# A change to a kernel

A Trainium2 kernel in Tile. Each change is traced through the code before it is run; then its result is given, and at the end why.

## The inputs

From the reference program:

~~~python
D_MODEL = 1024
BATCH = 1
SEQ = 512
DEPTH = 2
CHUNK = 64
NORM_EPS = 1e-6
FFN_HALF = 0.5
D_FF = 2816
A_HEAD_DIM = 64
A_WIDTH = D_MODEL // 2
A_HEADS = A_WIDTH // A_HEAD_DIM
W_LORA = 64
A_LORA = 64
G_LORA = 128
GN_EPS = 64e-5
A_PROJ = 3 * A_WIDTH + W_LORA + A_LORA + G_LORA
A_SPLITS = (A_WIDTH, 2 * A_WIDTH, 3 * A_WIDTH, 3 * A_WIDTH + W_LORA,
            3 * A_WIDTH + W_LORA + A_LORA)
B_WIDTH = D_MODEL // 2
B_BLOCKS = 8
B_BLOCK_DIM = B_WIDTH // B_BLOCKS
CONV_WIDTH = 4
LRU_C = 8.0
IN_PROJ = A_PROJ + 2 * B_WIDTH
C_HEAD_DIM = 64
C_HEADS = D_MODEL // C_HEAD_DIM
C_WIDTH = C_HEADS * C_HEAD_DIM
Q_BLOCK = 128
HEAD_DIM = 64
A_GROUPS = 4
A_WIDTH_2 = A_GROUPS * HEAD_DIM
A_CHUNK = 128
B_HEADS = 4
B_WIDTH_2 = B_HEADS * HEAD_DIM
RET_CHUNK = 128
ROPE_BASE = 10000.0
C_HEADS_2 = 8
C_KV_HEADS = 2
C_WIDTH_2 = C_HEADS_2 * HEAD_DIM
C_KV_WIDTH = C_KV_HEADS * HEAD_DIM
CMP_BLOCK = 32
CMP_STRIDE = 16
SEL_BLOCK = 64
N_SEL = 8
WINDOW = 512
CONV_WIDTH_2 = 3
def setup_inputs(seed=0):
    out = dict(first_inputs(seed))
    for name, value in second_inputs(seed + 1).items():
        if name != "x":
            out[name + "_2"] = value
    return out
def setup_inputs(seed=0):
    import zlib
    import numpy as np
    out = dict(_drawn_inputs(seed))
    spreads = {}
    factors = {'l0_k_k': 3.532, 'l0_gate_a_b': 8.0, 'l0_gate_x_b': 8.0}
    for name, (base, spread) in spreads.items():
        noise = np.random.default_rng([zlib.crc32(name.encode()), seed]).standard_normal(out[name].shape)
        drawn = base * np.exp(spread * noise) if base else spread * noise
        out[name] = __import__('jax').numpy.asarray(drawn.astype(out[name].dtype))
    for name, factor in factors.items():
        out[name] = (out[name] * factor).astype(out[name].dtype)
    return out
~~~

## The kernel

This version passes the check below. Parts that the changes do not touch are left out, as marked.

~~~python
from contextlib import ExitStack
import numpy as np
import concourse.bass as bass
import concourse.tile as tile
from concourse import mybir
from concourse._compat import with_exitstack
F32 = mybir.dt.float32
F32R = mybir.dt.float32r
AF = mybir.ActivationFunctionType
ALU = mybir.AluOpType
ADD, SUB, MUL, MAX, MIN = ALU.add, ALU.subtract, ALU.mult, ALU.max, ALU.min
P = 128
T = 512
D = 1024
DFF = 2816
# ... lines 16 to 20 left out
HALVES = (slice(0, 256), slice(256, 512))
FULL = slice(0, T)
# ... lines 23 to 55 left out
def hybrid_tables():
# ... lines 57 to 69 left out
    dec = [np.where(diff >= 0, np.exp(g * np.maximum(diff, 0)), 0.0) for g in lg]
# ... lines 71 to 75 left out
    tab = np.concatenate([cos, sin] + dec + [zeta] + xi + [perm, neg]
# ... lines 77 to 83 left out
class Net:
# ... lines 85 to 87 left out
        self.psum = ctx.enter_context(tc.tile_pool(name="ps", bufs=8, space=bass.MemoryType.PSUM))
# ... lines 89 to 94 left out
    def A(self, dt=F32):
        return self.pool.tile([P, T], dt, name=self.name("a"), tag="A", bufs=A_BUFS)
# ... lines 97 to 101 left out
    def PS(self):
        return self.psum.tile([P, T], F32, name=self.name("p"), tag="ps", bufs=8)
# ... lines 104 to 108 left out
    def tt(self, out, a, b, op):
        self.nc.vector.tensor_tensor(out, a, b, op=op)
    def stt(self, out, a, s, b, op0, op1):
        self.nc.vector.scalar_tensor_tensor(out, a, s, b, op0=op0, op1=op1)
    def ts(self, out, a, s1, op0, s2=None, op1=None):
        if op1 is None:
            self.nc.vector.tensor_scalar(out, a, s1, None, op0=op0)
        else:
            self.nc.vector.tensor_scalar(out, a, s1, s2, op0=op0, op1=op1)
    def mm(self, out, lhsT, rhs, start=True, stop=True, skip=False):
        self.nc.tensor.matmul(out, lhsT, rhs, start=start, stop=stop, skip_group_check=skip)
    def split(self, src):
        hi, lo = self.A(F32R), self.A(F32R)
        self.nc.scalar.copy(hi, src)
# ... lines 123 to 135 left out
    def load_cols(self, entries):
# ... lines 137 to 150 left out
        total = sum(n for _, n in groups)
        dst = self.pool.tile([P, total], F32, name=self.name("cols"))
        work, base = [], 0
        for parts, n in groups:
# ... lines 155 to 157 left out
            work.append(lambda parts=parts, n=n, base=base: self.fill_cols(dst, parts, n, base))
            base += n
        return work
    def fill_cols(self, dst, parts, n, base):
        st = self.pool.tile([P, P], F32, name=self.name("cst"), tag="cst", bufs=4)
        for name, ap, lo, take, at in parts:
            self.nc.sync.dma_start(st[at:at + take, :], ap[lo:lo + take, :])
        ps = self.PS()
        self.nc.tensor.transpose(ps[:, :n], st[:n, :], self.const("ident")[:n, :n])
        self.nc.vector.tensor_copy(dst[:, base:base + n], ps[:, :n])
        for name, ap, lo, take, at in parts:
            if name.endswith("_post_g") and "ffn" in name:
                g = dst[:, base + at:base + at + take]
                self.ts(g, g, 0.5, MUL)
# ... lines 172 to 174 left out
    def weave(self, *gens):
        todo = [[0.0, i, 1.0 / n, x] for i, (x, n) in enumerate(gens)]
# ... lines 177 to 181 left out
    def wsplit(self, w, k0, nk, segs, rows=None, pairs=False):
        ncols = sum(n for _, n in segs)
# ... lines 184 to 187 left out
        for c0, n in segs:
            if rows is None:
# ... lines 190 to 192 left out
            else:
                for ps, src in rows(w, k0, nk, c0, n):
# ... lines 195 to 197 left out
        if pairs:
            for g in range(2):
                src = raw[:, :m].rearrange("p (k g r d) -> p g k r d", g=2, r=4, d=64)[:, g]
                dst = [z[:, :m].rearrange("p (k r g d) -> p g k r d", g=2, r=4, d=64)[:, g] for z in (hi, lo)]
                self.nc.scalar.copy(dst[0], src)
                self.tt(dst[1], src, dst[0].bitcast(F32), SUB)
        else:
            self.nc.scalar.copy(hi[:, :m], raw[:, :m])
# ... lines 206 to 212 left out
    def chunks(self, w, segs, kt, kc=4, rows=None, pairs=False, start=0):
        for k0 in range(start, kt, kc):
            nk = min(kc, kt - k0)
            parts = [self.wsplit(w, k0, nk, [seg], rows, pairs) for seg in segs]
# ... lines 217 to 219 left out
    def all_chunks(self, *args, **kw):
        return [x for part in self.chunks(*args, **kw) for x in part]
# ... lines 222 to 227 left out
    def gemm_steps(self, w, segs, rhs, kc=4, begun=None, **kw):
        kt = len(rhs)
        psl, k0 = begun or ([None for _, n in segs for _ in range(n // P)], 0)
        for part in self.chunks(w, segs, kt, kc, start=k0, **kw):
            for n in range(len(psl)):
                for k, tiles in part:
                    if k == 0:
                        psl[n] = self.PS()
                    self.three(psl[n], tiles[n], rhs[k], FULL, k == 0, k == kt - 1)
                    yield
        yield psl
    def advance(self, gen, n):
        for _ in range(n):
# ... lines 241 to 243 left out
    def begin(self, w, segs, rhs, out, kc=4, **kw):
        psl = [self.PS() for _, n in segs for _ in range(n // P)]
        out.append((psl, len(rhs)))
        for part in self.chunks(w, segs, len(rhs), kc, **kw):
            for n, ps in enumerate(psl):
                for k, tiles in part:
                    self.three(ps, tiles[n], rhs[k], FULL, k == 0, False)
                yield
    def by_halves(self, w, segs, rhs, **kw):
        kt = len(rhs)
        ws = list(self.all_chunks(w, segs, kt, **kw))
        for sl in HALVES:
            psl = [self.PS() for _ in ws[0][1]]
            for k, tiles in ws:
                for ps, wt in zip(psl, tiles):
                    self.three(ps[:, :256], wt, rhs[k], sl, k == 0, k == kt - 1)
                    yield
            yield sl, psl
    def opening(self, start, rhs):
# ... lines 263 to 265 left out
        psl = [self.PS() for _ in ws[0][1]]
# ... lines 267 to 272 left out
    def gemm_tok(self, w, segs, rhs):
        kt = len(rhs)
        ncols = sum(n for _, n in segs)
        psl = [self.PS() for _ in range(NTT)]
        kc = 1024 // ncols
        for k0 in range(0, kt, kc):
            nk = min(kc, kt - k0)
            hi, lo = self.wsplit(w, k0, nk, segs)
            for j in range(NTT):
                js = slice(j * P, (j + 1) * P)
                for k in range(nk):
                    xh, xl = rhs[k0 + k]
                    first, last = (k0 + k == 0), (k0 + k == kt - 1)
# ... lines 286 to 291 left out
    def tok_pair(self, ws, rhs, jj):
        ps = self.PS()
        for k in range(KD):
            hi, lo = ws[k // 4]
            xh, xl = rhs[k]
            for u in range(2):
                js = slice((2 * jj + u) * P, (2 * jj + u + 1) * P)
                us = slice(u * 256, u * 256 + 256)
# ... lines 300 to 304 left out
    def column_tile(self, w, c0, rhs, every=4):
        ps = self.PS()
        for part in self.chunks(w, [(c0, P)], KD, kc=8):
            for k, (tile_,) in part:
# ... lines 309 to 311 left out
    def token_sums(self, accs, ps):
        n = 0
        for parts in accs:
            for j in range(parts[0].shape[1] // P):
                for i, acc in enumerate(parts):
# ... lines 317 to 323 left out
    def rstd(self, parts, eps, ps):
        ps = self.token_sums([parts], ps)
        v = self.S(4)[:, :ps.shape[1]]
        self.ts(v, ps, eps, ADD)
# ... lines 328 to 336 left out
        ps = ps[:, :dg.shape[1]]
# ... lines 338 to 347 left out
    def load_x(self, x):
        self.x = []
        rows = []
        for j in range(NTT):
# ... lines 352 to 354 left out
            rows.append(h)
        for k in range(KD):
            ps = self.PS()
            for j in range(NTT):
                self.nc.tensor.transpose(ps[:, j * P:(j + 1) * P],
                                         rows[j][k // 4][:, (k % 4) * P:(k % 4 + 1) * P],
                                         self.const("ident"))
            xt = self.A()
            (self.nc.scalar.copy if k % 2 else self.nc.vector.tensor_copy)(xt, ps)
            self.x.append(xt)
    def stats_steps(self):
# ... lines 366 to 368 left out
        ps = self.PS()
        r = self.rstd([acc], 1e-6, ps)
        self.columns = r
        dg = self.diagonal(r)
        yield
        R = self.A()
        self.nc.scalar.copy(R, self.spread(dg, ps))
        yield r, R
    def feed_gain(self, gname):
        def feed(k, sl, hi, lo):
            g = self.col(gname, k)
            self.act(hi[:, sl], self.x[k][:, sl], AF.Identity, scale=g)
            self.stt(lo[:, sl], self.x[k][:, sl], g, hi.bitcast(F32)[:, sl], MUL, SUB)
        return feed
    def feed_mod(self, l, o):
        def feed(k, sl, hi, lo):
            h = self.A()[:, sl]
            self.ts(h, self.x[k][:, sl], self.col(f"mod{l}", o + 8 + k), MUL, self.col(f"mod{l}", o + k), ADD)
            self.nc.scalar.copy(hi[:, sl], h)
            self.tt(lo[:, sl], h, hi.bitcast(F32)[:, sl], SUB)
        return feed
    def feed_all(self, feed):
        rhs = [(self.A(F32R), self.A(F32R)) for _ in range(KD)]
# ... lines 392 to 394 left out
    def postnorm(self, w, rhs, gname, feed, start, rows=None, begun=()):
# ... lines 396 to 398 left out
        for b in range(0, full, 2):
            done = begun[b // 2] if b // 2 < len(begun) else None
            for i, ps in enumerate(self.gemm(w, [(b * P, min(2, full - b) * P)], rhs, rows=rows, begun=done)):
                acc = self.accumulate(acc, ps)
                y = self.A()
                self.ts(y, ps, self.col(gname, b + i), MUL)
                ys.append(y)
        ys += [self.A() for _ in range(nl)]
        nxt = []
        last = self.by_halves(w, [(full * P, nl * P)], rhs, kc=8 // nl, rows=rows)
        first = self.opening(start, nxt)
        def statistics(sl, psl):
            part = acc[:, sl]
            for i, ps in enumerate(psl):
                sq = self.A()[:, sl]
                self.act(sq, ps[:, :256], AF.Square)
                self.tt(sq, part, sq, ADD)
                part = sq
                self.ts(ys[full + i][:, sl], ps[:, :256], self.col(gname, full + i), MUL)
            yield
            dg = self.diagonal(self.rstd([part], 1e-6, psl[0]))
# ... lines 420 to 430 left out
    def tail(self, last, first, statistics, operands):
        def along(work, sl, psl):
            steps = statistics(sl, psl)
            next(steps)
            self.advance(work, 4)
            next(steps)
            self.advance(work, 7)
# ... lines 438 to 442 left out
        R = along(first, sl, psl)
# ... lines 444 to 448 left out
    def hidden(self, w, rhs, psl, evacuate, between=None):
        steps = [(0, 2), (2, 1), (3, 1)] + [(b, 2) for b in range(4, KF, 2)]
        hid, last = [], []
        for b, n in steps:
            if b:
                work = self.gemm_steps(w, [(b * P, n * P), (DFF + b * P, n * P)], rhs, kc=8 // n)
                if b == 3 and between:
                    self.advance(work, 6)
                    next(between)
                    hid += evacuate(*last.pop(0))
                psl = self.complete(work)
# ... lines 460 to 484 left out
    def head_rsqrt(self, sqs, ones, value, op):
        n = len(sqs)
        ps = self.PS()
        for j in range(NTT):
            for p in range(n):
                o = (j * n + p) * 2
                self.mm(ps[:, o:o + 2], sqs[p][:, j * P:(j + 1) * P], self.const(ones))
        v, r = self.S(32), self.S(32)
        self.ts(v[:, :8 * n], ps[:, :8 * n], value, op)
        self.nc.gpsimd.tensor_tensor(r[:, :8 * n], v[:, :8 * n], self.const("mhalf")[:, :8 * n], op=ALU.pow)
        yield
        es = []
        for p in range(n):
            e = self.A()
            self.nc.vector.tensor_copy(
                e.rearrange("p (j h d) -> p j h d", j=NTT, h=2),
                r[:, :8 * n].rearrange("p (j q h) -> p q j h", j=NTT, q=n)[:, p].unsqueeze(3).to_broadcast([P, NTT, 2, 64]))
            es.append(e)
        yield
        out = []
        for p in range(n):
            ps = self.PS()
            for j in range(NTT):
                self.nc.tensor.transpose(ps[:, j * P:(j + 1) * P], es[p][:, j * P:(j + 1) * P], self.const("ident"))
            out.append(ps)
        return out
    def mixer0(self, rhs, psl, feed, start):
        nc, t = self.nc, self.t
        L = "l0_"
        w_in = t[L + "w_in"]
        tab = [self.A() for _ in range(2)]
        for i in range(2):
            nc.sync.dma_start(tab[i], t["rwkv_tab"][:, i * T:(i + 1) * T])
        mask = [tab[i // 8][:, i % 8 * 64:i % 8 * 64 + 64] for i in range(10)]
        strict, eye, level, level0T = mask[0], mask[1], mask[2:8], mask[8]
        incl = tab[1][:, 2 * 64:2 * 64 + P]
        w2a2 = self.A()
        nc.gpsimd.dma_start(w2a2[0:64, :], t[L + "w2"])
        nc.gpsimd.dma_start(w2a2[64:128, :], t[L + "a2"])
        g2 = self.A()
        nc.gpsimd.dma_start(g2, t[L + "g2"])
        onemu = self.pool.tile([P, 14], F32, name="onemu")
        self.ts(onemu, self.col(L + "mu", 0, 14), -1.0, MUL, 1.0, ADD)
        half = self.pool.tile([P, 16], F32, name="halves")
        for i, nm in enumerate(("w0", "a0", "k_a")):
            self.ts(half[:, i * 4:i * 4 + 4], self.col(L + nm, 0, 4), 0.5, MUL)
        self.ts(half[:, 12:], half[:, 8:12], -1.0, MUL, 1.0, ADD)
        hcol = lambda i, p: half[:, i * 4 + p:i * 4 + p + 1]
        c = float(np.exp(-0.5))
        q4 = [slice(i * P, (i + 1) * P) for i in range(4)]
        both = [slice(0, 64), slice(64, 128)]
        v3 = lambda z: z.rearrange("p (c t) -> p c t", t=64)
        over = lambda m, n: m.unsqueeze(1).to_broadcast([P, n, 64])
        reset = self.A()
        nc.gpsimd.tensor_copy(v3(reset), over(mask[9], 8))
        got = {}
        def shift(n, ps):
            p_, o = self.A(), self.A()
            self.tt(p_, ps, R, MUL)
            self.act(o, p_, AF.Identity, scale=onemu[:, n:n + 1])
            self.stt(o[:, 1:], p_[:, :T - 1], self.col(L + "mu", n), o[:, 1:], MUL, ADD)
            got[n] = o
        def project(*tiles):
            for n in tiles:
                for ps in self.column_tile(w_in, n * P, rhs, 2):
                    yield
                shift(n, ps)
                yield
        def exhaust(gen):
            for _ in gen:
                pass
        ahead = [self.column_tile(w_in, n * P, rhs) for n in (0, 8)]
        aps = [next(z) for z in ahead]
        steps = self.stats_steps()
        next(steps)
        next(ahead[0], None)
        _, R = next(steps)
        next(ahead[1], None)
        for n, ps in zip((12, 13, 4, 5), psl):
            shift(n, ps)
        lo, glo = got[12], got[13]
        self.act(lo[0:64, :], lo[0:64, :], AF.Tanh)
        self.act(glo, glo, AF.Tanh, scale=0.5)
        self.ts(glo, glo, 0.5, MUL, 0.5, ADD)
# ... lines 569 to 575 stand in the diff
                nc.tensor.transpose(ps[:, q4[j]], src[:, q4[j]], self.const("ident"))
            o = self.A()
            nc.scalar.copy(o, ps)
            return o
        def quadrants(ps, lhs, rhs_):
            for n in range(8):
                for rows in both:
                    self.mm(ps[rows, n * 64:n * 64 + 64], lhs(rows, n), rhs_(rows, n))
        def cells(tile_):
            return lambda rows, n: tile_[rows, n * 64:n * 64 + 64]
        def token_cells(tile_):
            return lambda rows, n: tile_[rows, n % 4 * P + n // 4 * 64:n % 4 * P + n // 4 * 64 + 64]
        ready = {}
        def prepare(p):
            sl = slice(p * P, (p + 1) * P)
            r, k, v = got.pop(p), got.pop(4 + p), got.pop(8 + p)
            ps = self.PS()
            self.mm(ps, w2a2[0:64, sl], lo[0:64, :])
            cs = self.A()
            self.act(cs, ps, AF.Tanh, bias=hcol(0, p), scale=0.5)
            self.ts(cs, cs, 0.5, MUL, 0.5, ADD)
            ps = self.PS()
            self.mm(ps, w2a2[64:128, sl], lo[64:128, :])
            th = self.A()
            self.act(th, ps, AF.Tanh, bias=hcol(1, p), scale=0.5)
            sq = self.A()
            self.act(sq, k, AF.Square, scale=self.col(L + "k_k", p))
            yield
            rs, = yield from self.head_rsqrt([sq], "blkind", 1e-24, MAX)
            yield
            pr, ip, k_h = self.A(), self.A(), self.A()
            nc.vector.tensor_tensor_scan(pr, reset, cs, 0.0, MUL, ADD)
            self.act(ip, pr, AF.Exp, scale=c)
            self.act(pr, pr, AF.Exp, scale=-c)
            self.ts(k_h, th, hcol(2, p), MUL, hcol(3, p), ADD)
            self.tt(k_h, k_h, k, MUL)
            yield
            self.stt(k, k, self.col(L + "k_k", p), rs, MUL, MUL)
            self.stt(th, th, 1.0, k, ADD, MUL)
            self.stt(th, th, 0.5, ip, MUL, MUL)
            self.tt(ip, k_h, ip, MUL)
            yield
            self.stt(k_h, k_h, self.col(L + "r_k", p), r, MUL, MUL)
            prv = v3(pr)
            self.stt(v3(k)[:, :, 1:], v3(k)[:, :, 1:], -1.0, prv[:, :, :63], MUL, MUL)
            self.ts(v3(k)[:, :, 0:1], v3(k)[:, :, 0:1], -1.0, MUL)
            self.tt(r, r, pr, MUL)
            yield
            ready[p] = k, th, ip, k_h, r, v, pr
        def pair(p):
            at, bt, kt, rk, rt[p], v, pr = ready.pop(p)
            prv = v3(pr)
            W, AK = self.A(), self.A()
            for lt, o in ((bt, W), (kt, AK)):
                for h in range(2):
                    ps = self.PS()
                    for n in range(8):
                        cs_ = slice(n * 64, n * 64 + 64)
                        self.mm(ps[both[n % 2], n // 2 * 64:n // 2 * 64 + 64], lt[both[h], cs_], at[both[h], cs_])
                    self.tt(v3(o[:, h * 256:h * 256 + 256]), v3(ps[:, :256]), over(strict, 4), MUL)
            yield
            X, Z, Q = self.A(), self.A(), self.A()
            wt = []
            for h in range(2):
                wt.append(self.PS())
                for n in range(8):
                    cs_ = slice(n * 64, n * 64 + 64)
                    self.mm(wt[h][both[n % 2], n // 2 * 64:n // 2 * 64 + 64], at[both[h], cs_], bt[both[h], cs_])
            self.tt(v3(Z), v3(W), over(level0T, 8), MUL)
            self.tt(v3(Z), v3(Z), over(eye, 8), ADD)
            for h in range(2):
                self.tt(v3(X[:, h * 256:h * 256 + 256]), v3(wt[h][:, :256]), over(level[0], 4), MUL)
            self.tt(v3(X), v3(X), over(eye, 8), ADD)
            nc.gpsimd.tensor_copy(plall[:, p * 8:p * 8 + 8].unsqueeze(2), prv[:, :, 63:64])
            pl = prv[:, :, 63:64].to_broadcast([P, 8, 64])
            held = {}
            def beside(l):
                if l == 1:
                    held["at"] = tokens(at)
                    v_t[p] = tokens(v)
                elif l in (2, 3):
                    h = l - 2
                    if h == 0:
                        RB[p], held["rk"] = [], []
                    for lt, dst in ((bt, RB[p]), (kt, held["rk"])):
                        ps = self.PS()
                        for j in range(4):
                            self.mm(ps[:, q4[j]], lt[both[h], q4[j]], rt[p][both[h], q4[j]])
                        o = self.A()
                        self.tt(o.rearrange("p (q t) -> p q t", t=P), ps.rearrange("p (q t) -> p q t", t=P),
                                incl.unsqueeze(1).to_broadcast([P, 4, P]), MUL)
                        dst.append(o)
                elif l == 4:
                    ps = self.PS()
                    for j in range(4):
                        for h in range(2):
                            self.mm(ps[both[h], q4[j]], v_t[p][:, j * P + h * 64:j * P + h * 64 + 64],
                                    held["rk"][h][:, q4[j]])
                    Y[p] = self.A()
                    nc.scalar.copy(Y[p], ps)
                    held["rk"] = None
                    ps = self.PS()
                    self.mm(ps, self.const("blk"), rk)
                    self.tt(rk, v, ps, MUL)
                    bonus[p] = rk
# ... lines 681 to 687 stand in the diff
                self.tt(v3(Q), v3(ps), over(level[l], 8), MUL)
                beside(l)
                yield
                if l < 5:
                    ps = self.PS()
                    quadrants(ps, cells(Z), cells(Q))
                    self.tt(X, X, ps, ADD)
                ps = self.PS()
                quadrants(ps, cells(Q), cells(Z))
                self.tt(Z, Z, ps, ADD)
                yield
            ps = self.PS()
            quadrants(ps, cells(AK), token_cells(v_t[p]))
            akv = Q
            nc.scalar.copy(akv, ps)
            GT[p] = self.A()
            for u, rows in enumerate(both):
                ps = self.PS()
                for j in range(4):
                    for h in range(2):
                        self.mm(ps[both[h], j * 64:j * 64 + 64], held["at"][rows, j * P + h * 64:j * P + h * 64 + 64],
                                Z[rows, h * 256 + j * 64:h * 256 + j * 64 + 64])
                nc.scalar.copy(GT[p].rearrange("p (j u t) -> p u j t", u=2, t=64)[:, u], v3(ps[:, :256]))
            yield
            ps = self.PS()
            quadrants(ps, cells(Z), cells(akv))
            H[p] = self.A()
            nc.scalar.copy(H[p], ps)
            yield
        yb, outs, scanned = {}, {}, set()
# ... lines 718 to 751 stand in the diff
            yield
        def norm(p):
            assert p in scanned
            d, sq = Y[p], self.A()
            ps = self.PS()
            self.mm(ps, self.const("blk_64"), d)
            self.tt(d, d, ps, SUB)
            self.act(sq, d, AF.Square)
            yield
            rs, = yield from self.head_rsqrt([sq], "blkind_64", 64e-5, ADD)
            yield
            ps = self.PS()
            self.mm(ps, g2[:, p * P:(p + 1) * P], glo)
            self.stt(d, d, self.col(L + "lnx_g", p), rs, MUL, MUL)
            self.stt(d, d, self.col(L + "lnx_b", p), bonus[p], ADD, ADD)
            self.tt(d, d, ps, MUL)
            outs[p] = self.split(d)
            yield
        def chain(*gens):
            for x in gens:
                yield from x
        conv, recurrence, gated = self.rglru(w_in, rhs, R, yb)
        def rows_(w_, k0, nk, c0, n):
            v = w_[(T if k0 < 4 else 0):, :]
            k0 %= 4
            return [(slice(0, P), v[k0 * P:(k0 + nk) * P, c0:c0 + n].rearrange("(k p) c -> p k c", p=P))]
        w_out, begun, mix = t[L + "w_out"], [], []
        def first(b):
            assert len(yb) == 4
            if not mix:
                mix.extend(self.split(yb[i]) for i in range(4))
            while len(mix) - 4 in outs:
                mix.append(outs[len(mix) - 4])
            assert len(begun) == b // 2
            yield from self.begin(w_out, [(b * P, 2 * P)], mix, begun, rows=rows_)
        parts = {"P": (pair, 14), "A": (prepare, 8), "s": (scan, 18), "n": (norm, 6), "c": (conv, KD // 2), "p": (project, KD // 2),
                 "r": (recurrence, 1), "g": (gated, KD // 2), "b": (first, 4)}
        def stream(names):
            for x in names:
                yield from parts[x[0]][0](int(x[1:]))
        for plan in ("A0/p1 p9",
                     "P0*0.88/A1/c0 p6 c1 r0 p2 r1 p10 c2*0.90",
                     "P1/A2*0.99/s0 n0/c3 p7 p3 r2 p11 r3*0.90",
                     "P2/A3*1.12/s1 n1*1.25/g1 g0*0.80",
                     "P3/s2 n2*1.25/g2 g3",
                     "s3 n3*1.10/b0 b2*0.81"):
            streams = [(x + "*1").split("*")[:2] for x in plan.split("/")]
            self.weave(*[(stream(x.split()), float(f) * sum(parts[y[0]][1] for y in x.split())) for x, f in streams])
        mix += [outs[i] for i in range(len(mix) - 4, 4)]
        return self.postnorm(w_out, mix, L + "mix_post_g", feed, start, rows_, begun)
    def rglru(self, w_in, rhs, R, yb):
        nc, t, L = self.nc, self.t, "l0_"
        gates_w = []
        gws = self.pool.tile([P, 1024], F32, name="gws", tag="H", bufs=2)
        nc.gpsimd.memset(gws, 0.0)
        for i, nm in enumerate(("gate_a_w", "gate_x_w")):
            gw = gws[:, i * T:(i + 1) * T]
            gv = gw.rearrange("p (b c) -> p b c", c=P)
            src = t[L + nm].rearrange("(b u) i j -> u i b j", u=2)
            for u in range(2):
                nc.gpsimd.dma_start(gv[u * 64:(u + 1) * 64, :, u * 64:(u + 1) * 64], src[u])
            gates_w.append(gw)
        s8 = self.softplus_neg(self.col(L + "lambda", 0, 4), 8.0)
        n8, gb = self.S(4), self.S(4)
        self.ts(n8, s8, -1.0, MUL)
        self.ts(gb, self.col(L + "gate_x_b", 0, 4), 0.5, MUL)
        hs, conv = {}, {}
        def convolved(p):
            for ps in self.column_tile(w_in, (14 + p) * P, rhs, 2):
                yield
            x_, xc = self.A(), self.A()
            self.tt(x_, ps, R, MUL)
            self.ts(xc, x_, self.col(L + "conv_w", 12 + p), MUL, self.col(L + "conv_b", p), ADD)
            for i in range(3):
                sh = 3 - i
                self.stt(xc[:, sh:], x_[:, :T - sh], self.col(L + "conv_w", 4 * i + p), xc[:, sh:], MUL, ADD)
            conv[p] = x_, xc
            yield
        def recurrence(p):
            x_, xc = conv.pop(p)
            gt = []
            for i, gw in enumerate(gates_w):
# ... lines 834 to 842 left out
            self.stt(u, u, 1.0, xc, ADD, MUL)
# ... lines 844 to 846 left out
            self.stt(th, xc, 1.0, th, ADD, MUL)
            self.act(th, th, AF.Sqrt)
            self.stt(th, th, 0.5, u, MUL, MUL)
# ... lines 850 to 862 left out
    def softplus_neg(self, lam, scale):
        S = lambda: self.S(4)
# ... lines 865 to 867 left out
        self.ts(den, e, 2.0, ADD)
# ... lines 869 to 872 left out
        self.ts(acc, z2, 1.0 / (2 * n + 1), MUL, 1.0 / (2 * n - 1), ADD)
        for j in range(n - 1, 0, -1):
            self.tt(acc, acc, z2, MUL)
            self.ts(acc, acc, 1.0 / (2 * j - 1), ADD)
        self.tt(acc, acc, z, MUL)
        self.ts(mx, lam, -1.0, MUL, 0.0, MAX)
        out = S()
        self.stt(out, acc, 2.0, mx, MUL, ADD)
        self.ts(out, out, scale, MUL)
        return out
    def mixer1(self, rhs, psl, feed, start):
# ... lines 884 to 887 left out
        def query(ps, scale):
            o = self.A()
            self.stt(o, ps, scale, R, MUL, MUL)
            yield
            a, b = self.A(F32R), self.A(F32R)
            nc.scalar.copy(a, o)
            nc.scalar.copy(b[lower], a[lower])
# ... lines 895 to 897 left out
        def key(ps):
# ... lines 899 to 901 left out
            a, b, l0, l1 = (self.A(F32R) for _ in range(4))
            nc.gpsimd.memset(l0[lower].bitcast(F32), 0.0)
            nc.gpsimd.memset(l1[upper].bitcast(F32), 0.0)
            nc.scalar.copy(a, o)
            self.tt(l0[upper], o[upper], a.bitcast(F32)[upper], SUB)
            self.tt(l1[lower], o[lower], a.bitcast(F32)[lower], SUB)
            nc.scalar.copy(b[lower], a[lower])
            nc.vector.tensor_copy(b[upper], a[lower])
            nc.scalar.copy(a[lower], a[upper])
            return a, b, l0, l1
        upper, lower = slice(0, 64), slice(64, 128)
# ... lines 913 to 922 left out
        def values(b, jj, ps):
            o = self.A()
            for u in range(2):
                us = slice(u * 256, u * 256 + 256)
# ... lines 927 to 931 left out
        for part in first:
            next(part)
# ... lines 934 to 937 left out
        _, R = next(steps)
# ... lines 939 to 942 left out
        for p in range(2):
            for _ in opened(p):
                pass
        consts = [self.A(F32R) for _ in range(1)]
        tri, low = consts[0][:, :P], consts[0][:, P:2 * P]
        nc.vector.tensor_copy(consts[0][:, :256], self.consts[:, slice(CONST_OFF["tri"][0], CONST_OFF["tri"][0] + 256)])
        self.tc.keep_in_program_order(nc.scalar.preload_act_table_set("natural_log_exp_and_others"))
        val = lambda p, j, h: v[p // 2, j][:, (p % 2) * P + h * 64:(p % 2) * P + h * 64 + 64]
        more = [["q2", "k2"], [], ["q3", "k3"], ["v1"], ["q4", "w1"], ["k4"], ["v2"], ["w2"], ["q5"], ["k5"],
                ["q6", "v3"], ["k6", "w3"], ["q7"], ["k7"], [], []]
        mix = []
        heads = [(p, h) for p in range(KD) for h in range(2)]
        def work(s):
            return [project(int(n), "qk".index(kind)) if kind in "qk" else products(int(n), "vw".index(kind))
                    for kind, n in (more[s] if s < len(more) else [])]
        before, atts, units, begun = None, [], work(0), []
        for s, (p, h) in enumerate(heads + [(None, None)]):
# ... lines 960 to 975 left out
            for unit in units:
                for _ in unit:
                    pass
            units = work(s + 1)
            for unit in units[:1]:
                next(unit)
            if s == len(heads) - 1:
                for _ in self.begin(t[L + "w_out"], [(0, 2 * P)], mix, begun):
                    pass
            if len(atts) == 2:
# ... lines 986 to 991 left out
                nc.scalar.copy(hi, out)
# ... lines 993 to 997 left out
    def stick(self, q, k, h, masks):
# ... lines 999 to 1002 left out
        ps = [self.PS(), self.PS(), self.PS()]
        z = view(ps)
        for i in (1, 3, 2, 0):
            at = slice(i * P, (i + 1) * P)
# ... lines 1007 to 1010 left out
        sp = [self.A() for _ in range(3)]
        hi, lo = [self.A(F32R) for _ in range(3)], [self.A(F32R) for _ in range(3)]
# ... lines 1013 to 1019 left out
        for x in (1, 2, 0):
            self.stt(sp[x][:, :wid[x]], ps[x][:, :wid[x]], 0.0, es[x], MAX, ADD)
# ... lines 1022 to 1024 left out
        for i in order:
            nc.scalar.copy(h_[i], s_[i])
# ... lines 1027 to 1029 left out
        att = [self.A() for _ in range(3)]
# ... lines 1031 to 1039 left out
    def modulation(self, l):
# ... lines 1041 to 1044 left out
        def piece(b, k):
            if b == 0 and k == 0:
                self.act(cond, self.col("c", 0, 8), AF.Tanh, scale=0.5)
                self.ts(cond, cond, 0.5, MUL, 0.5, ADD)
# ... lines 1049 to 1051 left out
            if k == 0:
                held["acc"] = self.pool.tile([P, 1024], F32, name=self.name("acc"), tag="H", bufs=2)
                self.ts(held["acc"], raw, cond[:, 0:1], MUL)
            else:
                self.stt(held["acc"], raw, cond[:, k:k + 1], held["acc"], MUL, ADD)
            if k == KD - 1:
# ... lines 1058 to 1066 left out
                if b in (1, 4):
                    self.ts(m, m, 1.0, ADD)
# ... lines 1069 to 1079 left out
    def post_ln(self, w, rhs, l, gate, ln, nxt, start, rows=None, begun=()):
# ... lines 1081 to 1085 left out
        def differ():
            ds.append(self.A())
            self.stt(ds[-1], self.x[len(ds) - 1], DN_ALPHA, pivot, MUL, SUB)
        def add(k, ps, sl=FULL):
            d = ds[k][:, sl]
            self.stt(d, ps, self.col(f"mod{l}", gate + k), d, MUL, ADD)
            return d
        def centred(tot):
# ... lines 1094 to 1097 left out
            self.ts(pivot, near, 2.0, MUL)
# ... lines 1099 to 1110 left out
        for b in range(0, full, 2):
            done = begun[b // 2] if b // 2 < len(begun) else None
            work = self.gemm_steps(w, [(b * P, min(2, full - b) * P)], rhs, rows=rows, begun=done)
            if b == 4:
                self.advance(work, 6)
                acc, tot = centred(tot), None
            psl = self.complete(work)
            for i, ps in enumerate(psl):
                if pivot is None:
                    v = self.A()
                    self.ts(v, self.x[b + i], DN_ALPHA, MUL)
# ... lines 1122 to 1127 left out
        for _ in range(nl):
            differ()
        nxt_rhs = []
        last = self.by_halves(w, [(full * P, nl * P)], rhs, kc=8 // nl, rows=rows)
        first = self.opening(start, nxt_rhs)
        def statistics(sl, psl):
            sums, squares = tot[:, sl], acc[:, sl]
            for i, ps in enumerate(psl):
# ... lines 1136 to 1144 left out
            self.stt(m2[:, :2], ps[:, 2:], 1e-5, m2[:, :2], ADD, SUB)
# ... lines 1146 to 1150 left out
        def operands(sl, RM):
            for k in range(KD):
# ... lines 1153 to 1155 left out
                if folded:
# ... lines 1157 to 1162 left out
                    self.ts(h, d, gs, MUL, bs, ADD)
# ... lines 1164 to 1167 left out
    def conv_ffn(self, l, rhs, psl, nxt, start, out=None):
        t = self.t
        def evacuate(b, n, ps):
            out = []
            for i in range(n):
                cv = []
                for u, c in ((ps[i], b + i), (ps[n + i], KF + b + i)):
# ... lines 1175 to 1177 left out
                    self.stt(o[:, 1:], u[:, :T - 1], w(1), o[:, 1:], MUL, ADD)
                    self.stt(o[:, 2:], u[:, :T - 2], w(0), o[:, 2:], MUL, ADD)
# ... lines 1180 to 1188 left out
    def last_ffn(self, l, rhs, psl, evacuate, out):
        nc, t = self.nc, self.t
        w = t["w_down"][l]
        rows = [self.pool.tile([P, 1024], F32, name=self.name("row"), tag="H", bufs=2) for _ in range(2)]
        gate, gain = rows
        bias = [self.A(), self.A()]
        xt = []
        def before():
            nc.gpsimd.dma_start(gain, t["ln2_g"][l:l + 1].to_broadcast([P, D]))
            for i in range(2):
                nc.gpsimd.dma_start(bias[i], t["ln2_b"][l:l + 1, i * T:(i + 1) * T].to_broadcast([P, T]))
                nc.scalar.copy(gate[:, i * T:(i + 1) * T], self.spread(self.diagonal(self.col(f"mod{l}", 40 + 4 * i, 4)), self.PS()))
# ... lines 1201 to 1213 left out
        def weights(k):
# ... lines 1215 to 1217 left out
            nc.scalar.copy(hi, raw)
            self.tt(lo, raw, hi.bitcast(F32), SUB)
            ws[k] = hi, lo
        def product(k, j, i):
            js, cs = slice(j * P, (j + 1) * P), slice(i * T, (i + 1) * T)
# ... lines 1223 to 1249 left out
        for j in range(NTT):
# ... lines 1251 to 1257 left out
            self.ts(v, mv[:, 1:2], 1e-5, ADD)
            nc.gpsimd.tensor_tensor(r, v, self.const("mhalf")[:, :1], op=ALU.pow)
            for i in range(2):
                self.stt(ds[i], ds[i], mv[:, 0:1], gain[:, i * T:(i + 1) * T], SUB, MUL)
            for i in range(2):
                self.stt(ds[i], ds[i], r, bias[i], MUL, ADD)
                nc.sync.dma_start(out[j * P:(j + 1) * P, i * T:(i + 1) * T], ds[i])
    def hybrid(self, l, rhs, first, nxt, start):
        nc, t = self.nc, self.t
        w = t["w_in2"][l]
        tab = [self.A() for _ in range(5)]
        for i in range(5):
            nc.sync.dma_start(tab[i], t["hybrid_tab"][:, i * T:(i + 1) * T])
        q4 = [slice(i * P, (i + 1) * P) for i in range(4)]
        v4 = lambda z: z.rearrange("p (q t) -> p q t", t=P)
        group = [slice(0, 64), slice(64, 128)]
        w1 = []
        for nm in "kv":
            w1.append([self.A().rearrange("p (j e) -> p j e", e=64) for _ in range(2)])
# ... lines 1277 to 1285 left out
        for i, nm in enumerate(("a_ln_g", "a_ln_b")):
# ... lines 1287 to 1295 left out
        for ps in first:
            q.append([self.A(F32R), self.A(F32R)])
            for g in range(2):
                self.act(q[-1][g][group[g]], ps[group[g]], AF.Identity, scale=0.125)
                self.stt(q[-1][g][group[1 - g]], ps[group[g]], 0.125, q[-1][g].bitcast(F32)[group[g]], MUL, SUB)
# ... lines 1301 to 1306 left out
        def keys(c0):
            for ps in self.column_tile(w, c0, rhs):
                pass
            kk.append([self.A(F32R) for _ in range(4)])
# ... lines 1311 to 1327 left out
        both, vals, gt = [self.A(), self.A()], [], self.pool.tile([P, 96], F32, name=self.name("g"), tag="gates", bufs=1)
        def others_of_nsa():
            keys(2560)
            yield
            for j, ps in enumerate(self.gemm_tok(w, [(2432, 128), (2688, 152)], rhs)):
                o = both[j // 2][:, j % 2 * 256:j % 2 * 256 + 256]
                nc.scalar.copy(o, ps[:, :256])
                vals.append((o[:, :P], o[:, P:]))
                self.act(gt[:, j * 24:j * 24 + 24], ps[:, 256:280], AF.Tanh, scale=0.5)
            self.ts(gt, gt, 0.5, MUL, 0.5, ADD)
# ... lines 1338 to 1342 left out
        def rows(w_, k0, nk, c0, n):
            if k0 == 0:
                return [(slice(0, P), w_[0:nk * P, c0:c0 + n].rearrange("(k p) c -> p k c", p=P))]
            v = w_[T:2 * T, c0:c0 + n].rearrange("(g r d) c -> g d r c", g=2, r=4)
            return [(slice(g * 64, g * 64 + 64), v[g]) for g in range(2)]
        rest, begun = others(), []
        def late():
            for _ in rest:
                pass
            yield from self.begin(t["w_out2"][l], [(0, 2 * P)], mix, begun, rows=rows)
        y = self.nsa(q, kk, vals, gt, kc, vz, tab, others_of_nsa(), rest, late())
        return self.post_ln(t["w_out2"][l], mix + y, l, 16, "ln1", nxt, start, rows, begun)
    def gating(self, us, vg, ln, ws, bs, mix):
        nc = self.nc
        ps = self.PS()
# ... lines 1358 to 1360 left out
        nc.scalar.copy(wst, ps)
# ... lines 1362 to 1366 left out
        for j in range(NTT):
            v3 = lambda z: z.rearrange("p (g d) -> p g d", d=64)
# ... lines 1369 to 1372 left out
            nc.vector.tensor_reduce(m, v3(vg[j]), axis=mybir.AxisListType.X, op=ADD)
            self.ts(m, m, 1.0 / 64, MUL)
            self.tt(v3(o), v3(vg[j]), b3(m), SUB)
            self.act(sq, o, AF.Square)
            nc.vector.tensor_reduce(q, v3(sq), axis=mybir.AxisListType.X, op=ADD)
            self.ts(q, q, 1.0 / 64, MUL, 1e-5, ADD)
            nc.gpsimd.tensor_tensor(r, q, self.const("mhalf")[:, :4], op=ALU.pow)
            self.tt(v3(o), v3(o), b3(r), MUL)
# ... lines 1381 to 1399 left out
        self.act(a, ps, AF.Identity, scale=scale)
# ... lines 1401 to 1407 left out
    def retention(self, l, w, rhs, tab, mix):
        nc = self.nc
        q4 = [slice(i * P, (i + 1) * P) for i in range(4)]
        v4 = lambda z: z.rearrange("p (q t) -> p q t", t=P)
        bc4 = lambda m: m.unsqueeze(1).to_broadcast([P, 4, P])
        dec = tab[2]
# ... lines 1414 to 1422 left out
        for jj in range(2):
# ... lines 1424 to 1426 left out
            nc.scalar.copy(o, ps)
# ... lines 1428 to 1431 left out
        for p in range(2):
# ... lines 1433 to 1436 left out
            for j in range(NTT):
                nc.tensor.transpose(ps[:, q4[j]], k[:, q4[j]], self.const("ident"))
            kt = self.A()
            nc.scalar.copy(kt, ps)
            sc = []
            for h in range(2):
                hs = slice(h * 64, h * 64 + 64)
                ps = self.PS()
                for j in range(NTT):
                    self.mm(ps[:, q4[j]], k[hs, q4[j]], q[hs, q4[j]])
                o = self.A()
                self.tt(v4(o), v4(ps), bc4(dec[:, q4[2 * p + h]]), MUL)
# ... lines 1449 to 1451 left out
            for j in range(NTT - 1):
                vz = self.A()
                self.tt(vz[:, :P], vr[j][:, p * P:(p + 1) * P], zeta[:, p * P:(p + 1) * P], MUL)
                for h in range(2):
                    hs = slice(h * 64, h * 64 + 64)
                    self.mm(kv[hs, j * 64:j * 64 + 64], kt[:, j * P + h * 64:j * P + h * 64 + 64],
# ... lines 1458 to 1460 left out
            for j in range(1, NTT - 1):
                for h in range(2):
                    hs = slice(h * 64, h * 64 + 64)
                    self.stt(st[hs, j * 64:j * 64 + 64], st[hs, j * 64 - 64:j * 64], CHUNK_DECAY[2 * p + h],
# ... lines 1465 to 1470 left out
            self.stt(g_, th, 1.0, ps, ADD, MUL)
            sg.append(g_)
            ps = self.PS()
            for j in range(NTT):
                for h in range(2):
                    hs = slice(h * 64, h * 64 + 64)
                    self.mm(ps[hs, q4[j]], vr[j][:, p * P + h * 64:p * P + h * 64 + 64], sc[h][:, q4[j]],
                            j == 0, False)
                    if j:
                        self.mm(ps[hs, q4[j]], st[hs, j * 64 - 64:j * 64], qx[hs, q4[j]], False, j == NTT - 1)
# ... lines 1481 to 1495 left out
        for p in range(2):
            o = ds[p]
            self.stt(o, o, self.col(f"b_gn_g{l}", p), rs[p], MUL, MUL)
            self.ts(o, o, self.col(f"b_gn_b{l}", p), ADD, 0.5, MUL)
# ... lines 1500 to 1502 left out
    def shifted_pairs(self, ps):
        st = self.pool.tile([P, 1024], F32, name=self.name("st"), tag="H", bufs=2).rearrange("p (g t) -> p g t", g=2)
        for g in range(2):
            gs = slice(g * 64, g * 64 + 64)
            self.nc.vector.tensor_copy(st[0:64, g, :], ps[gs, :])
            self.nc.scalar.copy(st[64:128, g, :T - 1], ps[gs, 1:])
        return st
    def position_parts(self, l, w1):
        pb = self.A()
        for i, nm in enumerate("kv"):
# ... lines 1513 to 1527 left out
        ps = self.PS()
# ... lines 1529 to 1536 left out
    def compressed_heads(self, hid, w2, kc):
        nc = self.nc
        ps = self.PS()
        vz, pv = self.A(), self.PS()
        nc.gpsimd.memset(vz, 0.0)
        for g in range(2):
            cs = slice(g * 31, g * 31 + 31)
# ... lines 1544 to 1548 left out
        for r in range(4):
            rs = slice(r * 32, r * 32 + 31)
# ... lines 1551 to 1555 left out
    def doubled(self, ps, *parts):
        halves = [slice(0, 64), slice(64, 128)]
        for g in range(2):
            hi, low = parts[g], parts[2 + g]
            self.nc.gpsimd.memset(low[halves[1 - g]].bitcast(F32), 0.0)
            for half in (halves[g], halves[1 - g]):
                self.nc.scalar.copy(hi[half], ps[halves[g]])
            self.tt(low[halves[g]], ps[halves[g]], hi.bitcast(F32)[halves[g]], SUB)
    def nsa(self, q, kk, vals, gt, kc, vz, tab, ready, rest, late):
        nc = self.nc
        X = mybir.AxisListType.X
        q4 = [slice(i * P, (i + 1) * P) for i in range(4)]
        group = [slice(0, 64), slice(64, 128)]
# ... lines 1569 to 1571 left out
        def scores(i, b, g):
# ... lines 1573 to 1575 left out
            for r0 in range(0, 4, per):
                ps = self.PS()
                for u in range(per):
                    o = u * n
                    self.products(ps[:, o:o + n], q[r0 + u][g], kk[b], g, q4[i], slice(0, n), u == 0, False)
# ... lines 1581 to 1596 left out
        def weights(i, b, g, sm, probs):
            nc.vector.reciprocal(sm, sm)
            self.tt(sm, sm, gates[i][:, 1 + b, g * 4:g * 4 + 4], MUL)
            for r in range(4):
                if r % 2:
                    self.ts(probs[r], probs[r], sm[:, r:r + 1], MUL)
# ... lines 1603 to 1605 left out
        def values(i, b, probs, out):
            for kt in range(i + 1):
                pts = []
                for g in range(2):
                    ps = self.PS()
                    for r in range(4):
                        nc.tensor.transpose(ps[:, q4[r]], probs[g][r][:, q4[kt]], self.const("ident"))
                    pts.append(self.A())
                    (nc.vector.tensor_copy if g else nc.scalar.copy)(pts[g], ps)
                for g in range(2):
                    self.mm(out[group[g], :], vals[kt][b][:, group[g]], pts[g], b == 0 and kt == 0, False, True)
                yield
        def blocks(i):
# ... lines 1619 to 1622 left out
            for g in range(2):
                ps = self.PS()
                for r in range(4):
                    self.products(ps[:, r * 32:r * 32 + 32], q[r][g], kc, g, q4[i], slice(0, 32), True, True)
# ... lines 1627 to 1636 left out
        def finish(i, pr, out):
# ... lines 1638 to 1642 left out
            for r in range(4):
                for g in range(2):
                    self.mm(out[group[g], q4[r]], vz[:, g * 256 + r * 64:g * 256 + r * 64 + 64],
                            pt[:, g * P:g * P + P], False, r == 3, True)
            if not y:
                for _ in range(2):
                    z = self.pool.tile([P, 1024], F32R, name=self.name("y"), tag="H", bufs=2)
                    y.append((z[:, :T], z[:, T:]))
                y.extend((self.A(F32R), self.A(F32R)) for _ in range(2))
            for r in range(4):
                hi, lo = y[r][0][:, q4[i]], y[r][1][:, q4[i]]
                nc.scalar.copy(hi, out[:, q4[r]])
                self.tt(lo, out[:, q4[r]], hi.bitcast(F32), SUB)
        steps = [(3, 0), (0, 0), (3, 1), (1, 0), (0, 1), (2, 0), (2, 1), (1, 1)]
        before, out, cmp_ = None, {}, {}
        cnt = iter("0200112003110110200111000110020301001101")
        def fill():
            for _ in range(int(next(cnt, 0))):
                next(rest, None)
        first = True
        for step in steps + [None]:
            work = iter(())
# ... lines 1665 to 1667 left out
            if before:
# ... lines 1669 to 1671 left out
                work = values(i, b, probs, out[i])
                for _ in range((i + 2) // 2):
                    next(work)
# ... lines 1675 to 1685 left out
            for _ in work:
# ... lines 1687 to 1703 left out
        for _ in late:
# ... lines 1705 to 1782 left out
~~~

## The check

Each version is built for the chip and then run in the instruction-level simulator with its race detector on. The run must end, and the outputs must be finite and agree with the reference within bounds. A version can fail by a data race, a semaphore race, a deadlock, NaN or inf, wrong values, a read of memory that it has not written, or a refusal by the build. The simulator fills memory that was never written with NaN and refuses most reads of bytes that still belong to an earlier tile. Tile gives a tile its slot at its first write; tiles of one tag take their slots in the order in which the code first writes them, while other ready work may be reordered; a deadlock over slots is found when the kernel is built.

## Change 1, to the kernel above

~~~diff
--- before.py
+++ after.py
@@ -569,7 +569,7 @@
         for n, ps in zip((0, 8), aps):
             shift(n, ps)
         plall = self.S(32)
-        rt, bonus, GT, H, RB, Y, bh_t, kh_t, v_t = ([None] * 4 for _ in range(9))
+        rt, bonus, GT, H, RB, Y, bh_t, KV, v_t = ([None] * 4 for _ in range(9))
         def tokens(src):
             ps = self.PS()
             for j in range(NTT):
@@ -681,7 +681,15 @@
                 else:
                     nc.gpsimd.tensor_tensor(v3(bt), v3(bt), pl, op=MUL)
                     nc.gpsimd.tensor_tensor(v3(kt), v3(kt), pl, op=MUL)
-                    bh_t[p], kh_t[p] = tokens(bt), tokens(kt)
+                    bh_t[p] = tokens(bt)
+                    kh_t, ps = tokens(kt), self.PS()
+                    for ch in range(8):
+                        rows = both[ch % 2]
+                        for h in range(2):
+                            at_ = slice(ch // 2 * P + h * 64, ch // 2 * P + h * 64 + 64)
+                            self.mm(ps[both[h], ch * 64:ch * 64 + 64], kh_t[rows, at_], v_t[p][rows, at_])
+                    KV[p] = self.A()
+                    nc.scalar.copy(KV[p], ps)
             for l in range(1, 6):
                 ps = self.PS()
                 quadrants(ps, cells(W), cells(X))
@@ -718,34 +726,33 @@
         def scan(p):
             both_, py = self.pool.tile([P, 1024], F32, name=self.name("sc"), tag="H", bufs=2), self.PS()
             work, U = both_[:, :T], both_[:, T:]
-            part = lambda i: work[:, i * P:i * P + P]
-            nc.gpsimd.memset(work, 0.0)
+            part = lambda i: work[:, i * 64:i * 64 + 64]
+            nc.gpsimd.memset(part(0), 0.0)
             yield
             state = part(0)
             for ch in range(8):
                 j, o = ch // 2, (ch % 2) * 64
                 rows, cs_ = slice(o, o + 64), slice(ch * 64, ch * 64 + 64)
-                tk = lambda h: slice(j * P + h * 64, j * P + h * 64 + 64)
                 u = U[:, j * P:j * P + P]
                 ps = self.PS()
-                self.mm(ps[rows, :P], GT[p][:, cs_], state)
+                for h in range(2):
+                    self.mm(ps[rows, both[h]], GT[p][both[h], cs_], state[both[h], :])
                 self.tt(u[rows, :].rearrange("t (h v) -> t h v", h=2), ps[rows, :P].rearrange("t (h v) -> t h v", h=2),
                         H[p].rearrange("t (h j v) -> t h j v", h=2, j=4)[rows, :, j, :], ADD)
                 dec = part(2)
-                self.ts(dec, state, plall[:, p * 8 + ch:p * 8 + ch + 1], MUL)
+                self.stt(dec, state, plall[:, p * 8 + ch:p * 8 + ch + 1], KV[p][:, cs_], MUL, ADD)
+                for h in range(2):
+                    self.mm(py[both[h], cs_], state[both[h], :], rt[p][both[h], cs_], ch == 0, False, True)
+                yield
                 pss = self.PS()
                 for h in range(2):
-                    self.mm(pss[both[h], both[h]], kh_t[p][rows, tk(h)], v_t[p][rows, tk(h)], True, False)
-                self.mm(py[:, cs_], state, rt[p][:, cs_], ch == 0, False, True)
-                yield
+                    tk = slice(j * P + h * 64, j * P + h * 64 + 64)
+                    self.mm(pss[both[h], :64], bh_t[p][rows, tk], u[rows, both[h]])
+                state = part(1 - ch % 2)
+                self.tt(state, dec, pss[:, :64], ADD)
+                to = slice(j * P + o, j * P + P)
                 for h in range(2):
-                    self.mm(pss[both[h], both[h]], bh_t[p][rows, tk(h)], u[rows, both[h]], False, True)
-                state = part(1 - ch % 2)
-                for h in range(2):
-                    self.tt(state[both[h], both[h]], dec[both[h], both[h]], pss[both[h], both[h]], ADD)
-                if ch % 2:
-                    for h in range(2):
-                        self.mm(py[both[h], q4[j]], u[:, both[h]], RB[p][h][:, q4[j]], False, True, True)
+                    self.mm(py[both[h], to], u[rows, both[h]], RB[p][h][rows, to], False, ch % 2 == 1, True)
                 yield
             self.tt(Y[p], Y[p], py, ADD)
             scanned.add(p)
~~~

### Trace

1. The hunks, in order.
 - Lines 569-575: the list `kh_t` becomes `KV`.
 - Branch l == 5 of `beside`: `kh_t` becomes a local tile. A new PSUM tile `ps` takes 16 matmuls (8 chunks, 2 heads), then goes to a new tag-"A" tile `KV[p]`.
 - `scan`, state: `part(i)` shrinks from 128 to 64 columns, and only `part(0)` is cleared.
 - `scan`, first product: one K=128 matmul into `ps[rows, :P]` becomes two with K=64.
 - `scan`, decay: `ts` becomes `stt` with `KV[p][:, cs_]` added.
 - `scan`, `py`: the state product becomes two K=64 products. The `u` product is issued every chunk over `u[rows]` and columns `to`.
 - `scan`, `pss`: only the `bh_t` product remains, 64 columns wide, and one full-height `tt` writes `state`.

2. Renaming. Does any read of `kh_t[p]` remain? The old `scan` had the only such read in the printed text, and it is removed. `KV[p]` is written at l == 5, and plan rows put P0 before s0, up to P3 before s3. `v_t[p]` is written at l == 1, before the new read at l == 5. These names hold.

3. Slots of tag "A". At l == 5 the branch writes `bh_t`, the local `kh_t` and `KV[p]`, one tile more than before. After that branch, the local can go, leaving `bh_t[p]` and `KV[p]` in place of the old two. `pair` later takes `GT[p]` and then `H[p]`, so its own later need is at least as large as one extra tile. `A_BUFS` is in lines left out, so the exact total cannot be formed, but growth is small. The PSUM tile is one [128, 512] fp32 bank. It is evacuated by `nc.scalar.copy(KV[p], ps)`, so it is short-lived.

4. Values in `KV`. For ch = 0, `rows` is 0:64 and `at_` is 0:64 for h = 0 and 64:128 for h = 1. `kh_t[rows, at_]` is tokens by key channels, and `v_t[p][rows, at_]` is tokens by value channels. The output lies at partitions `both[h]`, columns 0:64. For ch = 5, rows are 64:128 and `at_` starts at 256. For ch = 7, rows are 64:128, `at_` starts at 384, and columns are 448:512. All 512 columns are written on all 128 partitions, so the copy reads nothing unwritten. `kt` was scaled by `pl` before `tokens(kt)`. Values agree with the removed `pss` product.

5. State in `scan`. At ch = 0 `state` is `part(0)`, cleared on all partitions. `dec` is `part(2)` = columns 128:192, written before it is read. The new state is `part(1)` = 64:128. At ch = 1 it returns to `part(0)`, and at ch = 7 to `part(0)` again. Nothing uncleared is read. The old state was block diagonal, and its two nonzero blocks are now packed in 64 columns. Each product takes `state[both[h], :]` with `GT[p][both[h], cs_]`, giving the same sum. The `stt` operands are SBUF tensors at partition 0 plus a [128, 1] scalar, which is legal.

6. Accumulation bits in `py`. At ch = 0 both heads issue start=True. Head 0 clears quadrants 0-1 and head 1 quadrants 2-3, so neither clears the other. At ch = 0, `to` = 0:128, so columns 64:128 also receive `u[0:64]` times `RB[0:64, 64:128]`. Does that count the cross-chunk part twice? The old code took the full 128-row `RB` block for the same columns and also added the state at ch = 1, so the printed products contain the same terms. At ch = 1, `to` = 64:128 with rows 64:128. The remaining term, `RB` rows 64:128 on columns 0:64, is non-causal, and the `incl` mask must already make it zero. The table itself is left out. At ch = 6 `to` is 384:512 and at ch = 7 448:512. Every column is written.

7. Weave counts. `scan` yields once, then twice in each of 8 trips, then once: 18, as `"s": (scan, 18)` states. `pair` gains no yield. All `pss` products of one tile use the same `rows`, so that tile has a single row tile.

8. Row tiles within one bank. A 64-partition operand uses half of the array rows, chosen by its start partition. The Trainium skill (PSUM — Partial Sum Buffer) says that two TensorE writes from different row tiles of one tiling mode into one bank and quadrant raise a collision, or give silently wrong sums when very narrow. It leaves the synchronisation to software.
 - KV: ch 0, h 0 reads partitions 0:64 and writes `ps[0:64, 0:64]`. Ch 1, h 0 reads partitions 64:128 and writes `ps[0:64, 64:128]`. Same bank, same quadrants 0-1, different row tile. Only ch 0, h 1 stands between them, also on TensorE.
 - At ch 1, h 1 follows ch 0, h 1 in quadrants 2-3 in the same way. This repeats through ch 7.

9. Does anything order those writes? No other engine touches the tile before the copy, so no semaphore falls between them. Both are on one TensorE queue. The Trainium skill (TensorE: Matmul & The Clock Gate) says that matmuls on different row groups run concurrently, starting about 4 ns apart. In-order completion therefore does not keep their bank writes apart. Disjoint columns do not help either, since the rule goes by bank and quadrant.

10. The same question for `scan`. At ch = 0, `self.mm(ps[rows, both[h]], GT[p][both[h], cs_], state[both[h], :])` writes `ps[0:64, 0:64]` from row tile 0 and directly after it `ps[0:64, 64:128]` from row tile 64. Same bank and quadrants, back to back, nothing between. At ch = 7 the same occurs in quadrants 2-3. The old single K=128 matmul had no such pair. In `py`, at ch = 1 the state product of head 0 uses row tile 0 and the `u` product uses row tile 64, both into quadrants 0-1. There, `u` needs the VectorE add after `ps`, so these are looser.

11. Contrast with the unchanged products. `quadrants` pairs row tile and output rows, so different row tiles reach different quadrants. The W and AK products take a new `self.PS()` per `h` and fill only 256 columns. The GT products take a new `self.PS()` per `rows`. Each keeps one row tile per bank and quadrant. The new code mixes two in both places.

12. Weighing. Slots, values, has_written bits and initialisation close. The open fault is the row-tile conflict, first met in pair 0 at l == 5 in the KV bank, and again in `scan` at ch = 0. The order of issue gives it on every schedule. The forecast is a PSUM bank conflict, reported as a race. The remaining doubt is whether the simulator models row-tile concurrency; if it does not, the arithmetic would agree.

Verdict before the run: it fails with a data race (chance of passing: 30 in 100).

### Result

The version failed with a data race.

~~~text
PsumBankConflict: PSUM bank conflict (core 0): PE WRITE(p664_4033) and the earlier PE WRITE(p664_4033) both use PSUM bank 4, partitions 0-31, and nothing orders them: the earlier instruction is PE instruction #2508 and engine PE is only synchronized with PE instructions through #2507. PSUM collision: two Tensor Engine matmuls from different row tiles (stationary operands at SBUF partitions 0 and 64, tiling mode 64x64) write the same PSUM bank quadrant (partitions 0-63 and 0-63) without ordering. The PE array runs different row tiles of one tiling mode concurrently; on trn2 this is NRT error 1004 (PSUM_COLLISION) at 4 or more fp32 columns per matmul and silently wrong sums at 1-2 columns.
Prior Instruction I-4034 :  PE Matmult wait:S[Activation_49]>=227 out=[dt.float32@p664_4033_set:[[512, 64], [1, 64]]] in=[dt.float32@a600_3568_set:[[512, 64], [1, 64]], dt.float32@a663_4031_set:[[512, 64], [1, 64]]] start_tensor_calc=True stop_tensor_calc=True tile_size=(64, 64) tile_position=(0, 0) 
Current Instruction I-4036 :  PE Matmult out=[dt.float32@p664_4033_set+64:[[512, 64], [1, 64]]] in=[dt.float32@a600_3568_set+32768:[[512, 64], [1, 64]], dt.float32@a663_4031_set+32768:[[512, 64], [1, 64]]] start_tensor_calc=True stop_tensor_calc=True tile_size=(64, 64) tile_position=(64, 0) 
~~~

## Trying a fix

Steps 8 and 9 found it: `p664_4033` is the KV tile; I-4034 is chunk 0, I-4036 chunk 1, head 0, from row tiles 0 and 64. Step 10's `GT` pair, and `py`, share the slip. The repair must keep row tiles of one tiling mode in separate banks.

~~~diff
--- before.py
+++ after.py
@@ -683,12 +683,13 @@
                     nc.gpsimd.tensor_tensor(v3(kt), v3(kt), pl, op=MUL)
                     bh_t[p] = tokens(bt)
-                    kh_t, ps = tokens(kt), self.PS()
-                    for ch in range(8):
-                        rows = both[ch % 2]
-                        for h in range(2):
-                            at_ = slice(ch // 2 * P + h * 64, ch // 2 * P + h * 64 + 64)
-                            self.mm(ps[both[h], ch * 64:ch * 64 + 64], kh_t[rows, at_], v_t[p][rows, at_])
+                    kh_t = tokens(kt)
                     KV[p] = self.A()
-                    nc.scalar.copy(KV[p], ps)
+                    for u, rows in enumerate(both):
+                        ps = self.PS()
+                        for j in range(4):
+                            for h in range(2):
+                                at_ = slice(j * P + h * 64, j * P + h * 64 + 64)
+                                self.mm(ps[both[h], j * 64:j * 64 + 64], kh_t[rows, at_], v_t[p][rows, at_])
+                        nc.scalar.copy(KV[p].rearrange("p (j u t) -> p u j t", u=2, t=64)[:, u], v3(ps[:, :256]))
             for l in range(1, 6):
                 ps = self.PS()
@@ -735,9 +736,8 @@
                 rows, cs_ = slice(o, o + 64), slice(ch * 64, ch * 64 + 64)
                 u = U[:, j * P:j * P + P]
-                ps = self.PS()
                 for h in range(2):
-                    self.mm(ps[rows, both[h]], GT[p][both[h], cs_], state[both[h], :])
-                self.tt(u[rows, :].rearrange("t (h v) -> t h v", h=2), ps[rows, :P].rearrange("t (h v) -> t h v", h=2),
-                        H[p].rearrange("t (h j v) -> t h j v", h=2, j=4)[rows, :, j, :], ADD)
+                    ps = self.PS()
+                    self.mm(ps[rows, :64], GT[p][both[h], cs_], state[both[h], :])
+                    self.tt(u[rows, both[h]], ps[rows, :64], H[p][rows, h * 256 + j * 64:h * 256 + j * 64 + 64], ADD)
                 dec = part(2)
                 self.stt(dec, state, plall[:, p * 8 + ch:p * 8 + ch + 1], KV[p][:, cs_], MUL, ADD)
@@ -751,7 +751,7 @@
                 state = part(1 - ch % 2)
                 self.tt(state, dec, pss[:, :64], ADD)
-                to = slice(j * P + o, j * P + P)
-                for h in range(2):
-                    self.mm(py[both[h], to], u[rows, both[h]], RB[p][h][rows, to], False, ch % 2 == 1, True)
+                if ch % 2:
+                    for h in range(2):
+                        self.mm(py[both[h], q4[j]], u[:, both[h]], RB[p][h][:, q4[j]], False, True, True)
                 yield
             self.tt(Y[p], Y[p], py, ADD)
~~~

KV and the first scan product now keep one row tile per PSUM tile. In `py`, 64-row state products keep row half and output half equal; the `u` product regains K=128, and `retention` already mixes those two modes in one bank. No tag-"A" tile is added, each extra PSUM tile is read before the next is taken, and no yield moves. The doubt is a later fault in `scan`, which the first run never reached. Chance of passing: 88 in 100.

The patched version passed the check.

The patched version passed, but was not run on a chip. It cures the fault: KV, the `GT` products and `py` each keep one row tile of a mode per bank and quadrant. It gives up the per-chunk `u` product and the joint add over both heads. "Must keep row tiles … in separate banks" is too strong: patched `py` holds both in one bank, in different quadrants. No run tested a hunk alone.

## Why change 1 failed

By the Trainium skill (PSUM — Partial Sum Buffer), different row tiles of one tiling mode may not write one bank and quadrant unordered, at whatever columns. Before the change, `pss` took both its products from one `rows`, and the `GT`, state and `RB` products had K=128. A run on a chip would meet the fault: that page gives error 1004 from 4 fp32 columns per matmul, and these writes have 64.

The trace in hindsight. Step 8 decided it and named the reported pair, with step 9 showing that nothing orders it. Step 10's second fault, the two `GT` products into one `ps`, is real by the same rule. No run reported it, and the patched version lacks it.

Step 10 is false where it calls the `py` pairs "looser" because "`u` needs the VectorE add after `ps`". That add waits for the `GT` products, which are issued before the state product into `py`. It therefore orders nothing between the state and `u` products; no run reported this pair. The patched version lacks these 64-row `u` products.

The result settles step 12's doubt whether the simulator models row-tile concurrency. Step 3 rested on the left-out `A_BUFS`, and step 6 on the left-out mask table.

To carry over. When a change puts matmuls from different row tiles into one PSUM tile, as by K=64 halves of a K=128 matmul or by a loop over `rows`, list for each bank and quadrant the stationary operand's start partition. Where two different starts of one tiling mode meet there, one of them can be given another bank, another quadrant, the same start or another tiling mode (as the K=128 `u` product here), or be put behind a wait or an explicit drain that covers the earlier write itself.
